# Two-layer conditioned network with S5 state-space, convolution, pooling and MLP stages

A Trainium2 kernel in Tile, and a series of changes to it. Each change is traced through the code, then its result is given.

The kernel runs a first layer in `mixer0` from the pool "pre" and a second stage of MLP, pooling and output work from the pool "main". Matrix products that need more than one float32r pass split each operand into a high and a low part, and TensorE adds three products per pair in PSUM. The eight steps of the state-space part use prepared tiles such as `GT`, `E3`, `Rt`, `O` and `Kt`; VectorE scans the states, and ScalarE copies results out of PSUM. Buffers are tiles with tags, each tag having a fixed number of slots. Tile derives every semaphore from the reads and writes of the tiles, and a tile takes over a slot only after all accesses to the slot's earlier tile.

## The inputs

The reference program's inputs, by name, type and shape:

~~~text
x: float32 [1, 512, 1024]
c: float32 [1, 1024]
ctx: float32 [1, 256, 1024]
c_ctx: float32 [1024]
w_ada: float32 [2, 1024, 6144]
b_ada: float32 [2, 6144]
norm_mix_g: float32 [2, 1024]
norm_mlp_g: float32 [2, 1024]
w_in: float32 [1, 1024, 1536]
w_out: float32 [1, 1024, 1024]
s5_lam_re: float32 [1, 2, 32, 64]
s5_lam_im: float32 [1, 2, 32, 64]
s5_log_step: float32 [1, 2, 32]
s5_b_re: float32 [1, 2, 32, 64, 16]
s5_b_im: float32 [1, 2, 32, 64, 16]
s5_c_re: float32 [1, 2, 32, 16, 64]
s5_c_im: float32 [1, 2, 32, 16, 64]
s5_d: float32 [1, 512]
s5_w_glu: float32 [1, 512, 512]
conv_w: float32 [1, 31, 512]
conv_b: float32 [1, 512]
conv_ln_g: float32 [1, 512]
conv_ln_b: float32 [1, 512]
pool_w: float32 [1, 4, 256, 256]
pool_b: float32 [1, 4, 256]
pool_scale: float32 [1, 1024]
mlp_w1: float32 [2, 1024, 4096]
mlp_w2: float32 [2, 4096, 1024]
final_g: float32 [1024]
~~~

## The kernel

This version passes the check below. Parts that the changes do not touch are left out, as marked.

~~~python
import math
import numpy as np
import concourse.bass as bass
import concourse.tile as tile
from concourse import mybir
F32 = mybir.dt.float32
F32R = mybir.dt.float32r
I32 = mybir.dt.int32
AF = mybir.ActivationFunctionType
OP = mybir.AluOpType
PSUM = bass.MemoryType.PSUM
DRAM = bass.MemoryType.DRAM
D = 1024
L = 512
LC = 256
KT = 8
NG = 32
PH = 16
T = 8
NCH = L // T
NCC = LC // T
NJ = NCH + NCC
FF = 4096
EPS = 1e-6
CONVK = 31
WINS = (2, 4, 8, 16)
NLEV = 7
GQ = 4
NST = NG // GQ
VP = L + 31
X4 = L + 28
SLOT = 544
RING0 = (3, 2, 2)
RING1 = (4, 3, 3)
NTMP = 5
PACE = "000000001201010013323223210322001332222132021330"
ENG = dict(
    wg="VVVV", gl="VVVV", yl="VVVV", ge="S", z="S", ul="VVVVVVVV", ucl="VVVVVVVV", pos="VVVVVVVV", ph="V", bb="V", eb="V",
    g="VVVVVVVVVVVVVVVVVVVVVVVVVVVVVVVVVVVVVVVVVVVVVVVV", e="VVVVVVVVVVVVVVVVVVVVVVVVVVVVVVVVVVVVVVVVVVVVVVVV", o="VVVVVVVVVVVVVVVVVVVVVVVVVVVVVVVVVVVVVVVVVVVVVVVV",
    ra="VVVVVVVVVVVVVVVV", um="VVVVVVVVVVVVVVVVVVVVVVVVVVVVVVVV", ua="VVVVVVVVVVVVVVVVVVVVVVVVVVVVVVVV",
    wv="VVVVVVVV", ln="VVVV", wo="VVVVVVVVVVVVVVVV",
# ... lines 42 to 46 left out
GLT = "mnsc"
WT = "cc"
YB = 1
AT = "c"
WU = "r"
REV = (1,)
CWH = ("h", "h", "h", "wraw")
WSEQ = ("1A", "0A", "0B", "1B")
NT = "m"
ZS = 1
UT = "smsmsmsm"
GTG = "mm"
KTG = "mn"
KQ = "P"
XQ = "P"
OQ = "P"
FOG = 2
FILL0 = ("v0 a3", "", "")
FILL = ("v1", "", "c0 v2 a2", "c1 c2 v3", "a3 y", "c3", "h k a4 n", "w7 z", "g w9 w9")
NREST = (1, 1, 1, 1, 2, 2, 2, 2)
NB = 16
LB = 5
CORD = ((), (), (), (0, 1), (2, 3, 4), (), (), (5, 6, 7))
SLOTS = dict(e=4, r=2, g=2, cv=3)
HALF = (slice(0, L // 2), slice(L // 2, L))
POOLSRC = (slice(0, 264), slice(264, L))
# ... lines 73 to 78 left out
GELU_C = 2.0 * math.sqrt(2.0 / math.pi)
SM = {}
# ... lines 81 to 85 left out
SMW = _o
def body(tc, I, out, dbg=None):
    nc = tc.nc
    V, S, G, PE = nc.vector, nc.scalar, nc.gpsimd, nc.tensor
    dma = nc.sync.dma_start
    def dq(t, i):
        return S.dma_start if t[i % len(t)] == "S" else dma
    def tt(e, o, a, b, op):
        e.tensor_tensor(o, a, b, op=op)
    def mul(e, o, a, b):
        e.tensor_tensor(o, a, b, op=OP.mult)
    def add(e, o, a, b):
        e.tensor_tensor(o, a, b, op=OP.add)
    def sub(e, o, a, b):
        e.tensor_tensor(o, a, b, op=OP.subtract)
    def ts(o, a, s1, op0, s2=None, op1=None):
        if s2 is None:
            V.tensor_scalar(o, a, s1, None, op0=op0)
        else:
            V.tensor_scalar(o, a, s1, s2, op0=op0, op1=op1)
    def stt(o, a, s, b, op0, op1):
        V.scalar_tensor_tensor(o, a, s, b, op0=op0, op1=op1)
    def f(ap):
        return ap.bitcast(F32)
    def E(what, i):
        t = ENG[what]
        return {"V": V, "G": G, "S": S}[t[i % len(t)]]
    def EC(what, i=0):
        return [E(what, 6 * i + k) for k in range(6)]
    def copy(e, o, a):
        if e is S:
            S.activation(o, a, AF.Copy)
        else:
            e.tensor_copy(o, a)
    def split(o_h, o_l, src, eh, el):
        copy(eh, o_h, src)
        sub(el, o_l, src, f(o_h))
    def mm3(ps, wh, wl, xh, xl, first, last):
        PE.matmul(ps, wh, xh, start=first, stop=False)
        PE.matmul(ps, wh, xl, start=False, stop=False)
        PE.matmul(ps, wl, xh, start=False, stop=last)
    with tc.tile_pool(name="persist", bufs=1) as P, tc.tile_pool(name="ps", bufs=1, space=PSUM) as PS:
        nh = P.tile([128, KT, L], F32R, name="nh")
        nl = P.tile([128, KT, L], F32R, name="nl")
        sm = P.tile([128, SMW], F32, name="sm")
        ident = P.tile([128, 128], F32, name="ident")
        ones = P.tile([128, 128], F32, name="ones")
        mod = P.tile([128, 2, 6, KT], F32, name="mod")
        def smv(n):
            o, w = SM[n]
            return sm[:, o:o + w]
# ... lines 137 to 139 left out
        def rsqrt_small(ps_ap, m, n, scale):
            x = P.tile([128, 4], F32, name="rs_x", tag="rs_x", bufs=2)[:m, :n]
            y = P.tile([128, 4], F32, name="rs_y", tag="rs_y", bufs=2)[:m, :n]
            ts(x, ps_ap, scale, OP.mult, EPS, OP.add)
            tt(G, y, x, mhalf[:m, :n], OP.pow)
            return y
        def blocks(ntok):
            nj = -(-ntok // 128)
            while ntok % nj:
                nj += 1
            return nj, ntok // nj
        def bcast_rsqrt(sums, ntok, dim, tag="m"):
            nj, m = blocks(ntok)
            ps = bank("ps_ms", tag)
            for j in range(nj):
                for i, sq in enumerate(sums):
                    PE.matmul(ps[:m, j:j + 1], sq[:, j * m:(j + 1) * m], ones[:, 0:1], start=i == 0,
                              stop=i == len(sums) - 1)
            y = rsqrt_small(ps[:m, :nj], m, nj, 1.0 / dim)
            dg = tmp("dg")[:m, 0:ntok]
            mul(V, dg.rearrange("p (a b) -> p a b", a=nj), ident[:m, None, :m].to_broadcast([m, nj, m]),
                y[:, :, None].to_broadcast([m, nj, m]))
            pr = bank("ps_r", tag)
            PE.matmul(pr[:, :ntok], ones[:m], dg, start=True, stop=True)
            return pr[:, :ntok]
        def bank2(nm):
            return PS.tile([128, 2, 512], F32, name=nm, tag="s2", bufs=1)
        def bank(nm, tag):
            return PS.tile([128, 512], F32, name=nm, tag=tag, bufs=dict(s=2, c=2, m=1, n=1)[tag])
        def tmp(nm, n=512, dt=F32):
            return P.tile([128, 512], dt, name=nm, tag="t", bufs=NTMP)[:, :n]
        def htile(nm, shape):
            return P.tile(shape, F32, name=nm, tag="H", bufs=1)
        dma(sm, I["sm"])
        G.memset(ones, 1.0)
        mhalf = P.tile([128, 4], F32, name="mhalf")
# ... lines 176 to 179 left out
        class Ring:
            def __init__(self, pool, bufs):
                self.pool, self.bufs = pool, bufs
            def raw(self, src, shape):
                w = self.pool.tile([128] + list(shape), F32, name="wraw", tag="wraw", bufs=self.bufs[0])
                dma(w, src)
                return w
            def get(self, src, shape, eh=S, el=V):
                w = self.raw(src, shape)
                wh = self.pool.tile([128] + list(shape), F32R, name="whi", tag="whi", bufs=self.bufs[1])
                wl = self.pool.tile([128] + list(shape), F32R, name="wlo", tag="wlo", bufs=self.bufs[2])
                copy(eh, wh, w)
                a, b, c = (x if len(shape) == 2 else x.rearrange("p a b c d -> p (a b) c d") for x in (wl, w, wh))
                n = a.shape[1]
                for i in range(0, n, n // (2 if el is G else 1)):
                    sl = slice(i, i + n // (2 if el is G else 1))
                    sub(el, a[:, sl], b[:, sl], f(c[:, sl]))
                return wh, wl
        posr = smv("posr").rearrange("p (d r) -> p d r", d=4)
        posc = smv("posc").rearrange("p (d r) -> p d r", d=4)
        def load_x(t, src):
            for d0 in range(0, KT, 2):
                dma(t[:, d0:d0 + 2], I[src][:, d0:d0 + 2])
        def add_pos(e, t, d):
            hv = t[:, d].rearrange("p (r c) -> p r c", r=8)
            pe = posr[:, d, :, None] if d < 4 else posc[:, d - 4, None, :]
            add(e, hv, hv, pe.to_broadcast([128, 8, 64]))
        def add_pos_k(e, t, d):
            hv = t[:, d].rearrange("p (k r m) -> p k r m", k=T, r=8)
            if d < 4:
                pe = posr[:, d, None, :, None]
            else:
                pe = posc[:, d - 4].rearrange("p (m k) -> p k m", k=T)[:, :, None, :]
            add(e, hv, hv, pe.to_broadcast([128, T, 8, 8]))
# ... lines 214 to 225 left out
        def norm_scale(h, tk, a, b):
            n = tk.stop - tk.start
            R = bcast_rsqrt(sumsq(h, tk), n, D)
            for d in range(KT):
                t = tmp("tn", n)
                stt(t, h[:, d, tk], a(d), R, OP.mult, OP.mult)
                yield d, t, b(d)
        def split_shift(o_h, o_l, t, b):
            S.activation(o_h, t, AF.Identity, bias=b)
            stt(o_l, t, b, f(o_h), OP.add, OP.subtract)
        def mlp_norm(h, l, tk):
            for d, t, b in norm_scale(h, tk, lambda d: mod[:, l, 4, d:d + 1], lambda d: mod[:, l, 3, d:d + 1]):
                split_shift(nh[:, d, tk], nl[:, d, tk], t, b)
        def out_proj(ring, h, d, parts, tk, tags="sc"):
            n = tk.stop - tk.start
            ps = bank("ps_o", tags[d % 2])[:, :n]
            for part in parts:
                wh, wl = ring.get(I["wout"][d, part], [4, 128], el=E("wo", 2 * d + part))
                for kt in range(4):
                    x = 4 * part + kt
                    mm3(ps, wh[:, kt], wl[:, kt], nh[:, x, tk], nl[:, x, tk],
                        part == parts[0] and kt == 0, part == parts[-1] and kt == 3)
            stt(h[:, d, tk], ps, mod[:, 0, 2, d:d + 1], h[:, d, tk], OP.mult, OP.add)
        def mixer0(P0):
            ring = Ring(P0, RING0)
            PG = P0.tile([128, NST, 4, GQ, T], F32, name="PG")
            PO = P0.tile([128, NST, 4, GQ, T], F32, name="PO")
            ph = P0.tile([128, 2, NLEV, NG], F32, name="ph")
            R8 = P0.tile([128, NG], F32, name="R8")
            EB = P0.tile([128, 2, NG, NB], F32, name="EB")
            Bb = P0.tile([128, NST, 3, GQ, PH], F32, name="Bb")
            Cc = P0.tile([128, NST, 3, GQ, PH], F32, name="Cc")
            dsk = P0.tile([PH, NG], F32, name="dsk")
            sd = P0.tile([128, GQ, 15 * PH], F32, name="sd")
            stage = sd[0:PH]
            Dd = sd[32:32 + PH].rearrange("p a b -> p (a b)")[:, 0:NG * PH].rearrange("p (q h) -> p q h", h=PH)
            S2 = P0.tile([128, KT, 32], F32, name="S2")
            sel = P0.tile([128, 32], F32, name="sel")
            def w4(nm, tag, dt=F32, n=512):
                w = dict(cv=SLOT, g=1024, r=2 * GQ * NJ).get(tag, 512)
                return P0.tile([128, w], dt, name=nm, tag=tag, bufs=SLOTS[tag])[:, :n]
            lre = P0.tile([128, NG], F32, name="lre")
            lim = P0.tile([128, NG], F32, name="lim")
            lst = P0.tile([128, NG], F32, name="lst")
            dma(lst, I["lst"])
            dma(lre, I["lam"][:, 0])
            x0 = htile("x0", [128, KT, L])
            load_x(x0, "xK")
            ctx = P0.tile([128, KT, LC], F32, name="ctx", tag="A")
            G.memset(S2, 0.0)
            cs = P0.tile([128, 2, KT], F32, name="cs")
            cT = smv("c").rearrange("p (v k) -> p v k", v=2)
            S.activation(cs, cT, AF.Sigmoid)
            mul(V, S2[:, :, 0:2].rearrange("p k v -> p v k"), cT, cs)
            V.tensor_reduce(sel, ident.rearrange("p (j r) -> p r j", j=4), axis=mybir.AxisListType.X, op=OP.add)
            def ada_half(src):
                w = w4("wah", "g", n=1024).rearrange("p (k m) -> p k m", m=128)
                for i in range(2):
                    dma(w[:, 4 * i:4 * i + 4], src[:, 4 * i:4 * i + 4])
                return [w[:, k] for k in range(KT)]
            def ada_full(src):
                w = ring.raw(src, [KT, 128])
                return [w[:, k] for k in range(KT)]
            def ada_pe(srcs, ld, tag="n"):
                n = len(srcs)
                ws = [l(src) for l, src in zip(ld, srcs)]
                def go():
                    ps = bank("ps_ada", tag)
                    for i, w in enumerate(ws):
                        for kt in (0, 2, 4, 6, 1, 3, 5, 7):
                            j = kt // 2
                            PE.matmul(ps[32 * j:32 * j + 32, i * 128:i * 128 + 128], S2[:, kt, :], w[kt],
                                      start=kt % 2 == 0, stop=kt % 2 == 1, tile_position=(0, 32 * j))
                    a = P0.tile([128, 256], F32, name="ada", tag="ada", bufs=1)[:, :n * 128]
                    copy(S, a, ps[:, 0:n * 128])
                    p2 = ps[:, 256:256 + 2 * n]
                    for i in range(n):
                        PE.matmul(p2[:, 2 * i:2 * i + 2], a[:, i * 128:i * 128 + 128], sel[:, 0:2], start=True, stop=True)
                    return p2.rearrange("p (m v) -> p m v", v=2)
                return go
            scr = P0.tile([128, NG * 128], F32, name="scr", tag="U")
            used = [0]
            def small(n=NG, dt=F32):
                r = scr[:, used[0]:used[0] + n]
                used[0] += n
                return r.bitcast(dt) if dt is not F32 else r
            sx = P0.tile([128, 2, L], F32, name="sx", tag="ysb")
            Rs = [small(L), small(LC)]
            def norm_x():
                for d in range(KT):
                    add_pos_k(E("pos", d), x0, d)
                    if d < 2:
                        S.activation(sx[:, d], x0[:, d], AF.Square)
                    else:
                        q = w4("sq", "cv")
                        S.activation(q, x0[:, d], AF.Square)
                        add(V, sx[:, d % 2], sx[:, d % 2], q)
                add(V, sx[:, 0], sx[:, 0], sx[:, 1])
                copy(S, Rs[0], bcast_rsqrt([sx[:, 0]], L, D))
            def norm_c():
                qs = []
                for d in range(0, KT, 2):
                    q = w4("sq", "cv")
                    S.activation(q.rearrange("p (a b) -> p a b", a=2), ctx[:, d:d + 2], AF.Square)
                    if qs:
                        add(V, qs[0], qs[0], q)
                    qs.append(q)
                add(V, qs[0][:, 0:LC], qs[0][:, 0:LC], qs[0][:, LC:2 * LC])
                copy(S, Rs[1], bcast_rsqrt([qs[0][:, 0:LC]], LC, D))
            Br_, Bi_ = (P0.tile([128, NG * PH], F32, name="Bx", tag="K2", bufs=2) for _ in range(2))
            u2 = bank2("ux")
            ux = [bank("ux", "s"), bank("ux", "s"), u2[:, 0], u2[:, 1]]
            uc = [bank("uc", "c") for _ in range(2)]
            ab = P0.tile([128, KT, 2, 2], F32, name="ab")
            adas, wus = {}, {}
            def u_load(d):
                adas[d] = ada_pe([I["wada0"][d, 0], I["wada0"][d, 1]], (ada_half, ada_full))
                wus[d] = w4("wu", WU[d % len(WU)])
                dma(wus[d], I["win_u"][d])
                if d == 0:
                    dma(ctx, I["ctxT"])
                if d == 2:
                    dma(lim, I["lam"][:, 1])
                    dma(Br_, I["B"][:, 0])
                    dma(Bi_, I["B"][:, 1])
                if d == 3:
                    dma(Cc, I["C"])
                    dma(dsk, I["dsk"])
            def u_ada(d):
                p2 = adas[d]()
                bd = bada[:, 0].rearrange("p (m d) -> p m d", d=KT)[:, 0:2, d, None].to_broadcast([128, 2, 2])
                add(V, ab[:, d], p2, bd)
                ts(ab[:, d, 1], ab[:, d, 1], 1.0, OP.add, gv[:, 0, d:d + 1], OP.mult)
            whl = {}
            def u_mod(src, R, n, d, v, oh, ol, el):
                t = tmp("tn", n)
                stt(t, src, ab[:, d, 1, v:v + 1], R, OP.mult, OP.mult)
                split_shift(oh, ol, t, ab[:, d, 0, v:v + 1])
            def u_mm(xh, xl, d, dst):
                wh, wl = whl[d]
                for i, ps in enumerate(dst):
                    ks = slice(128 * i, 128 * i + 128)
                    PE.matmul(ps, xh[:, ks], wh, start=d == 0, stop=False)
                    PE.matmul(ps, xh[:, ks], wl, start=False, stop=False)
                    PE.matmul(ps, xl[:, ks], wh, start=False, stop=d == KT - 1)
            def w_step(d):
                if d in (0, 1):
                    w = P0.tile([128, 2, GQ, T + 2, PH], F32R, name="wuhl", tag="O", bufs=2).rearrange("p r q t h -> p (r q t h)")
                    whl[d] = w[:, 0:512], w[:, 512:1024]
                else:
                    whl[d] = w4("wuh", "e", F32R), w4("wul", "e", F32R)
                split(*whl[d], wus[d], S, V)
            def x_step(d):
                u_mod(x0[:, d], Rs[0], L, d, 0, nh[:, d], nl[:, d], E("ul", d))
                u_mm(nh[:, d], nl[:, d], d, ux)
            def c_step(d):
                c2 = w4("c2", "cv", F32R)
                ch, cl = c2[:, 0:LC], c2[:, LC:2 * LC]
                u_mod(ctx[:, d], Rs[1], LC, d, 1, ch, cl, E("ucl", d))
                u_mm(ch, cl, d, uc)
            def expm(x, n, e_out, em_out):
# ... lines 387 to 389 left out
                V.tensor_copy(kf, ki)
                stt(fr, kf, -LN2H, x, OP.mult, OP.add)
                stt(fr, kf, -LN2L, fr, OP.mult, OP.add)
                ts(p, fr, 1.0 / math.factorial(7), OP.mult)
                for i in range(6, 0, -1):
                    stt(p, p, 1.0 / math.factorial(i), fr, OP.add, OP.mult)
                ts(ki, kf, 127.0, OP.add, 8388608.0, OP.mult)
                s = f(ki)
                if e_out is not None:
                    stt(e_out, p, 1.0, s, OP.add, OP.mult)
                if em_out is not None:
                    ts(em_out, s, -1.0, OP.add)
                    mul(V, p, p, s)
                    add(V, em_out, em_out, p)
            def cmul(e, orr, oi, ar, ai, br, bi, t):
                mul(e[0], orr, ar, br)
                mul(e[1], t, ai, bi)
                sub(e[2], orr, orr, t)
                mul(e[3], oi, ar, bi)
                mul(e[4], t, ai, br)
                add(e[5], oi, oi, t)
            dt_, a2, ea, em = small(), small(2 * NG), small(2 * NG), small(2 * NG)
            PW = small(2 * (T + 1) * NG).rearrange("p (r k q) -> p r k q", r=2, q=NG)
            def discretise():
# ... lines 414 to 417 left out
                expm(a2, 2 * NG, ea, em)
                V.tensor_copy(R8, ea[:, NG:2 * NG])
                NA = 2 * NG
                ang, mi, mf, z, sn, co, cm1 = (small(NA, dt) for dt in (F32, I32, F32, F32, F32, F32, F32))
# ... lines 422 to 424 left out
                V.tensor_copy(mf, mi)
                stt(ang, mf, -PI2A, ang, OP.mult, OP.add)
                stt(ang, mf, -PI2B, ang, OP.mult, OP.add)
                stt(ang, mf, -PI2C, ang, OP.mult, OP.add)
                ts(ang, ang, 0.5, OP.mult)
                mul(V, z, ang, ang)
                ts(sn, z, 1.0 / math.factorial(13), OP.mult)
                for i in (11, 9, 7, 5, 3):
                    stt(sn, sn, (-1.0) ** ((i - 1) // 2) / math.factorial(i), z, OP.add, OP.mult)
                stt(sn, sn, 1.0, ang, OP.add, OP.mult)
                ts(co, z, 1.0 / math.factorial(12), OP.mult)
                for i in (10, 8, 6, 4, 2):
                    stt(co, co, (-1.0) ** (i // 2) / math.factorial(i), z, OP.add, OP.mult)
                ts(co, co, 1.0, OP.add)
                stt(ph[:, 1, 0:2].rearrange("p a b -> p (a b)"), sn, 2.0, co, OP.mult, OP.mult)
                stt(cm1, sn, -2.0, sn, OP.mult, OP.mult)
                ts(ph[:, 0, 0:2].rearrange("p a b -> p (a b)"), cm1, 1.0, OP.add)
                tph = small(2 * NG).rearrange("p (a b) -> p a b", a=2)
                for lv in range(2, LB + 2):
                    r, i = ph[:, 0, lv - 1], ph[:, 1, lv - 1]
                    mul(V, tph, ph[:, :, lv - 1], ph[:, :, lv - 1])
                    stt(ph[:, 1, lv], r, 2.0, i, OP.mult, OP.mult)
                    sub(V, ph[:, 0, lv], tph[:, 0], tph[:, 1])
                for ri, x in enumerate((co, sn)):
                    copy(S, EB[:, ri, :, 0], x[:, NG:NA])
                lmr, lmi = small(), PW[:, 1, 1]
                G.memset(PW[:, 0, 0], 1.0)
                G.memset(PW[:, 1, 0], 0.0)
                mul(V, lmr, em[:, 0:NG], ph[:, 0, 0])
                add(V, lmr, lmr, cm1[:, 0:NG])
                mul(V, lmi, ea[:, 0:NG], ph[:, 1, 0])
                mul(V, PW[:, 0, 1], ea[:, 0:NG], ph[:, 0, 0])
                n = 1
                tpw = small(4 * NG)
                while n < T:
                    pr, pi = (PW[:, x, n][:, None, :].to_broadcast([128, n, NG]) for x in (0, 1))
                    cmul([V] * 6, PW[:, 0, n + 1:2 * n + 1], PW[:, 1, n + 1:2 * n + 1], PW[:, 0, 1:n + 1],
                         PW[:, 1, 1:n + 1], pr, pi, tpw[:, :n * NG].rearrange("p (a b) -> p a b", a=n))
                    n *= 2
# ... lines 464 to 475 left out
                mul(V, cfi, cfi, den)
                def rows(o, ks, lo, sg):
                    for r, x, a in ((0, 0, 1.0), (1, 0, 1.0), (2, 1, sg), (3, 1, -sg)):
                        S.activation(o[lo:lo + 64, :, r], PW[lo:lo + 64, x, ks, :].rearrange("p k (s q) -> p s q k", q=GQ),
                                     AF.Copy, scale=a)
# ... lines 481 to 484 left out
            def discretise_b(cfr, cfi):
                mul(V, Dd, ident[0:PH, None, 0:PH].to_broadcast([PH, NG, PH]), dsk[:, :, None].to_broadcast([PH, NG, PH]))
                def bc(ap):
                    return ap.rearrange("p (s q) -> p s q", q=GQ)[:, :, :, None].to_broadcast([128, NST, GQ, PH])
                def gh(t):
                    return t.rearrange("p (s q h) -> p s q h", q=GQ, h=PH)
                t = gh(w4("tb", "cv")[:, :512])
                cmul(EC("bb"), Bb[:, :, 0], Bb[:, :, 1], gh(Br_), gh(Bi_), bc(cfr), bc(cfi), t)
                copy(S, Bb[:, :, 2], Bb[:, :, 0])
                S.activation(Cc[:, :, 1], Cc[:, :, 1], AF.Copy, scale=-1.0)
            def phases():
                te = small(NG * NB // 2)
                n, lv = 1, 1
                while n < NB:
                    pr, pi = (ph[:, x, lv, :, None].to_broadcast([128, NG, n]) for x in (0, 1))
                    cmul(EC("eb"), EB[:, 0, :, n:2 * n], EB[:, 1, :, n:2 * n], EB[:, 0, :, 0:n], EB[:, 1, :, 0:n], pr, pi,
                         te[:, 0:NG * n].rearrange("p (q m) -> p q m", q=NG))
                    n *= 2
                    lv += 1
            def step_params(st):
                qs = slice(GQ * st, GQ * st + GQ)
                if st % 3 == 2:
                    O = hslice(2 * CWN, 2 * OW).rearrange("p (r q t h) -> p r q t h", r=2, q=GQ, t=T + 2)
                    Kt = hslice(2 * CWN + 2 * OW, GQ * T * PH)
                else:
                    O = P0.tile([128, 2, GQ, T + 2, PH], F32, name="O", tag="O", bufs=2)
                    Kt = P0.tile([128, GQ * T * PH], F32, name="Kt", tag="K2", bufs=2)
                Kt = Kt.rearrange("p (q m) -> p q m", q=GQ)
                full4 = [128, 2 * GQ, T, PH]
                def pairmul(o, P4, X3, t):
                    p = P4[:, st].rearrange("p r q k -> p (r q) k")
                    x = X3[:, st].rearrange("p r q h -> p (r q) h")
                    for out, i, j in ((o, 0, 0), (t, 2 * GQ, GQ)):
                        mul(V, out, p[:, i:i + 2 * GQ, :, None].to_broadcast(full4), x[:, j:j + 2 * GQ, None, :].to_broadcast(full4))
                    add(V, o, o, t)
                def v4(t):
                    return t.rearrange("p (q k h) -> p q k h", q=2 * GQ, k=T)
                gg = w4("gg", "g", n=1024)
                pairmul(v4(gg), PG, Bb, v4(w4("tg", "g", n=1024)))
                GT = P0.tile([128, GQ, 2, 128], F32, name="GT", tag="GT", bufs=1)
                for qp in range(GQ // 2):
                    ps = bank("ps_g", GTG[qp])
                    for q2 in range(2):
                        for ri in range(2):
                            qq = qp * 2 + q2
                            PE.transpose(ps[:, (q2 * 2 + ri) * 128:(q2 * 2 + ri + 1) * 128],
                                         gg[:, (ri * GQ + qq) * 128:(ri * GQ + qq + 1) * 128], ident)
                    copy(S, GT[:, qp * 2:qp * 2 + 2].rearrange("p a b c -> p (a b c)"), ps)
                E3 = P0.tile([128, 3, GQ, NJ], F32, name="E3", tag="E3", bufs=2)
                te = w4("te", "g")
                mid = NJ // 2
                na = mid // NB - 1
                copy(S, E3[:, 0:2, :, mid:mid + NB], EB[:, :, qs])
                full = [128, GQ, na, NB]
                pr, pi = (ph[:, x, LB:LB + na, qs].rearrange("p a q -> p q a")[:, :, :, None].to_broadcast(full) for x in (0, 1))
                er, ei = (EB[:, x, qs, None, :].to_broadcast(full) for x in (0, 1))
                cmul(EC("e", st), *(t[:, :, mid + NB:NJ].rearrange("p q (a b) -> p q a b", a=na) for t in (E3[:, 0], E3[:, 1])), er, ei,
                     pr, pi, te[:, 0:GQ * na * NB].rearrange("p (q a b) -> p q a b", q=GQ, a=na))
                copy(S, E3[:, 0:3:2, :, mid - 1::-1], E3[:, 0:2, :, mid:NJ])
                S.activation(E3[:, 1, :, mid - 1::-1], E3[:, 1, :, mid:NJ], AF.Copy, scale=-1.0)
                S.activation(E3[:, 2, :, mid:NJ], E3[:, 1, :, mid:NJ], AF.Copy, scale=-1.0)
                Rt = P0.tile([128, 2, GQ, NJ], F32, name="Rt", tag="Rt", bufs=1)
                G.memset(Rt[:, :, :, 0:1], 0.0)
                copy(S, Rt[:, :, :, 1:NJ], R8[:, None, qs, None].to_broadcast([128, 2, GQ, NJ - 1]))
                om = O.rearrange("p r q t h -> p (r q) t h")
                pairmul(om[:, :, 1:T + 1], PO, Cc, v4(w4("to", "g", n=1024)))
                for lo, x in ((0, 0), (64, T + 1)):
                    copy(S, om[lo:lo + 64, :, x], Cc[lo:lo + 64, st, 0:2].rearrange("p r q h -> p (r q) h"))
                kf, kb = bank("ps_k", KTG[0]), bank("ps_k", KTG[1])
                for qq in range(GQ):
                    q = GQ * st + qq
                    for lo, ps, t0 in ((0, kf, 0), (64, kb, 2)):
                        for ri in range(2):
                            PE.matmul(ps[32 * qq:32 * qq + PH, 0:T * PH],
                                      Bb[lo:lo + 64, st, ri, qq],
                                      O[lo:lo + 64, ri, qq, t0:t0 + T].rearrange("p a b -> p (a b)"), start=ri == 0,
                                      stop=ri == 1, tile_position=(lo, 32 * qq))
                n = (T - 1) * PH
                for qq in range(GQ):
                    r = slice(32 * qq, 32 * qq + PH)
                    copy(S, stage[:, qq, 0:n], kb[r, 0:n])
                    copy(S, stage[:, qq, n:], kf[r, 0:T * PH])
                    add(V, stage[:, qq, n:n + PH], stage[:, qq, n:n + PH], kb[r, n:n + PH])
                add(V, stage[:, :, n:n + PH], stage[:, :, n:n + PH], Dd[:, qs])
                for k in range(T):
                    dq(KQ, k)(Kt[16 * k:16 * k + 16], stage[:, :, PH * k:PH * k + T * PH])
                return dict(O=O, Kt=Kt, GT=GT, E3=E3, Rt=Rt)
            def step_main(st, W, ysb):
                q0 = GQ * st
                pv = bank2("ps_v")
                for ri in range(2):
                    ps = pv[:, ri]
                    for qq in range(GQ):
                        o = ps[:, qq * NJ:(qq + 1) * NJ]
                        g = W["GT"][:, qq, ri]
                        PE.matmul(o[0:64], g[:, 0:64], U[:, q0 + qq, 0:NJ], start=True, stop=True, tile_position=(0, 0))
                        PE.matmul(o[64:128], g[:, 64:128], U[:, q0 + qq, 127:31:-1], start=True, stop=True,
                                  tile_position=(0, 64))
                def flat(x):
                    return x.rearrange("p r q j -> p r (q j)")
                E3 = flat(W["E3"])
                n = GQ * NJ
                pair = [128, 2, n]
                v = pv[:, :, 0:n]
                rr, tv = (w4(x, "r", n=2 * n).rearrange("p (r m) -> p r m", r=2) for x in ("rr", "tv"))
                mul(V, rr, v, E3[:, 0, None].to_broadcast(pair))
                mul(V, tv, v[:, ::-1], E3[:, 1:3])
                add(V, rr, rr, tv)
                rf = rr.rearrange("p r m -> p (r m)")
                V.tensor_tensor_scan(rf, W["Rt"].rearrange("p r q j -> p (r q j)"), rf, initial=0.0, op0=OP.mult, op1=OP.add)
                js = slice(NCC - 1, NJ - 1)
                r4 = rr.rearrange("p r (q j) -> p r q j", q=GQ)
                x, y, sc = (w4(nm, "e").rearrange("p (r q j) -> p r q j", r=2, q=GQ) for nm in ("ua", "ub", "sc"))
                mul(V, x, r4[:, :, :, js], W["E3"][:, 0, None, :, js].to_broadcast([128, 2, GQ, NCH]))
                mul(V, y, r4[:, ::-1, :, js], W["E3"][:, 2:0:-1, :, js])
                add(V, x, x, y)
                copy(S, sc[0:64], x[0:64])
                copy(S, sc[64:128, :, :, NCH - 1::-1], x[64:128])
                sc = sc[:, 0], sc[:, 1]
                ps = bank("ps_y", "s")
                for i in range(GQ // 2):
                    for x in range(3):
                        for gh in range(2):
                            qq = i * 2 + gh
                            lh = (U[:, q0 + qq, NCC:NJ], sc[0][:, qq], sc[1][:, qq])[x]
                            rh = (W["Kt"][:, qq], W["O"][:, 0, qq, 1:T + 1].rearrange("p a b -> p (a b)"),
                                  W["O"][:, 1, qq, 1:T + 1].rearrange("p a b -> p (a b)"))[x]
# ... lines 612 to 615 left out
                S.activation(ysb[:, :, i0:i0 + ni].rearrange("p k i h -> p i k h"),
                             ps[:, 0:ni * 128].rearrange("p (i k h) -> p i k h", i=ni, k=T), AF.Copy)
            ges = []
            def y_out(bb, ysb):
                xs = [w4("yx", "e"), w4("yx", "e")]
# ... lines 621 to 629 left out
                for gh in range(2):
                    x = xs[gh]
                    t = w4("ge", "e") if bb else P0.tile([128, 512], F32, name="ge", tag="ge", bufs=2)
# ... lines 633 to 659 left out
            def conv(j, vp):
# ... lines 661 to 663 left out
                CW = hslice(j % 2 * CWN, CWN) if CWH[j] == "h" else P0.tile([128, CWN], F32, name="CW", tag=CWH[j], bufs=RING0[0])
                CW = CW.rearrange("p (a b c) -> p a b c", a=4, b=8)
# ... lines 666 to 675 left out
            def conv_norm(cacc):
# ... lines 677 to 694 left out
                R = bcast_rsqrt([s2], L, 512, NT)
# ... lines 696 to 704 left out
            def gt_tile():
                return P0.tile([128, GQ * 256], F32R, name="gw", tag="GT", bufs=1)[:, 0:512]
            def glu_load():
                for j in range(4):
                    w = ring.raw(I["wglu"][j], [4, 128]).rearrange("p a b -> p (a b)")
                    if j % 2 == 0:
                        g2 = w4("gw", "g", F32R, 1024)
                    wh = g2[:, j % 2 * 512:j % 2 * 512 + 512]
                    wl = gt_tile() if j == 3 else w4("gw", "cv", F32R)
                    split(wh, wl, w, S, E("wg", j))
                    gw.append([t.rearrange("p (a b) -> p a b", a=4) for t in (wh, wl)])
            def glu_gate():
                pss = [bank("ps_gl", GLT[j]) for j in range(4)]
                def mms(j, ks, terms, first, last):
                    wh, wl = gw[j]
                    for k in ks:
                        for i, t in enumerate(terms):
                            PE.matmul(pss[j], wl[:, k] if t == "l" else wh[:, k], nl[:, k] if t == "x" else nh[:, k],
                                      start=first and k == ks[0] and i == 0, stop=last and k == ks[-1] and i == len(terms) - 1)
                for j in range(4):
                    mms(j, (0, 1), "hlx", True, False)
                for j in range(4):
                    mms(j, (2, 3), "hl", False, False)
                for j in range(4):
                    mms(j, (2, 3), "x", False, True)
                    sg = w4("glu", "e")
                    S.activation(sg, pss[j], AF.Sigmoid)
                    mul(V, ges[j], ges[j], sg)
                for j in range(4):
                    y = ges[j]
                    split(nh[:, j], nl[:, j], y, S, E("gl", j))
            QS = []
            u_load(0)
            u_ada(0)
            norm_x()
            u_load(1)
            w_step(0)
# ... lines 742 to 760 left out
            Z = P0.tile([96, NG, T, PH], F32, name="Z", tag="A")
            U = P0.tile([128, NG, 128], F32, name="U", tag="U")
# ... lines 763 to 782 left out
            CWN = 4 * 8 * 32
            OW = GQ * (T + 2) * PH
            def hslice(o, n):
                return hx[:, o:o + n]
            cvt = P0.tile([128, 4 * X4 + 4 * L], F32, name="cvt", tag="A")
            x4 = cvt[:, 0:4 * X4].rearrange("p (c t) -> p c t", c=4)
            cw = smv("cw").rearrange("p (j x) -> p j x", j=4)
            def ada_rest(m, d):
                p2 = ada_pe([I["wada0b"][m - 2, d], I["wada0b"][m - 2, d + 1]], (ada_full, ada_full), AT)()
                add(V, mod[:, 0, m, d:d + 2], p2[:, :, 0], bada[:, 0, m * KT + d:m * KT + d + 2])
# ... lines 793 to 829 left out
            for st in range(NST):
                if st % (NST // 2) == 0:
                    ysbs.append(P0.tile([128, T, 8, PH], F32, name="ysb", tag=("ysb", "ysb2")[st * 2 // NST if YB == 2 else 0]))
# ... lines 833 to 840 left out
        with tc.tile_pool(name="pre", bufs=1) as P0:
            EPOS = (V, G, V, G, V, G, V, G)
            h, oparts = mixer0(P0)
        with tc.tile_pool(name="main", bufs=1, reuse_waits="tile") as M:
            crow = M.tile([128, D], F32, name="crow", tag="junk")
            csil = M.tile([128, D], F32, name="csil", tag="csil")
# ... lines 847 to 855 left out
            def ada_dve(l, m, d, idx):
                w = ring.raw(I["wadaT"][idx], [D])
                junk = M.tile([128, D], F32, name="junk", tag="junk", bufs=1)
                r = M.tile([128, 1], F32, name="adr", tag="adr", bufs=4)
                V.scalar_tensor_tensor(junk, w, 1.0, csil, op0=OP.mult, op1=OP.mult, accum_out=r)
                ts(mod[:, l, m, d:d + 1], r, bada[:, l, m * KT + d:m * KT + d + 1], OP.add)
            def take(pace=list(PACE)):
                for _ in range(int(pace.pop(0)) if pace else len(jobs)):
                    if jobs:
                        jobs.pop(0)()
            def big(nm, shape, dt=F32R):
                return M.tile([128, 8 * 528], dt, name=nm, tag=nm[:2], bufs=2)[:, 0:math.prod(shape)].rearrange(
                    "p (%s) -> p %s" % ((" ".join("abcdef"[:len(shape)]),) * 2),
                    **dict(zip("abcdef", shape)))
            hid = {}
            def up(l, q, tk=slice(0, L), el="w"):
# ... lines 872 to 875 left out
                for i in range(8):
# ... lines 877 to 880 left out
                    t = M.tile([128, 512], F32, name="rl", tag="rl", bufs=3)[:, :n]
# ... lines 882 to 888 left out
            def down(l, q, tk=slice(0, L), el="w"):
                n = tk.stop - tk.start
                hh, hl = hid[q]
                for d in range(KT):
                    wh, wl = ring.get(I["w2"][l, q, d], [8, 128], el=E(el, d))
                    ps = bank("ps_2", "sc"[d % 2])[:, :n]
                    for i in range(8):
                        mm3(ps, wh[:, i], wl[:, i], hh[:, i, tk], hl[:, i, tk], i == 0, i == 7)
                    stt(h[:, d, tk], ps, mod[:, l, 5, d:d + 1], h[:, d, tk], OP.mult, OP.add)
                    take()
            def run(l, order):
                for fn, q in order:
                    fn(l, q)
                    if fn is down:
                        del hid[q]
            def fin_sc(l, m, gi):
                ts(mod[:, l, m], mod[:, l, m], 1.0, OP.add)
                mul(V, mod[:, l, m], mod[:, l, m], gv[:, gi])
            gs = M.tile([128, 2, KT], F32, name="gs")
            def fin_pool():
                mul(V, gs[:, 0], mod[:, 1, 2], smv("psc"))
                mul(V, gs[:, 1], gs[:, 0], smv("pb"))
# ... lines 911 to 921 left out
            PWT = (("junk", "csil"), ("pw0", "pw1"))
            pw = []
            for i in range(2):
                w = ring.raw(I["pw"][2 * i:2 * i + 2].rearrange("g p m k c -> p g m k c"), [2, 2, 2, 128])
                pw.append([M.tile([128, 2, 2, 2, 128], F32R, name="pw", tag=t, bufs=1) for t in PWT[i]])
                split(*pw[i], w, S, V)
            xps = M.tile([128, KT, 288], F32, name="xps")
            G.memset(xps[:, :, 8:16], 0.0)
            G.memset(xps[:, :, 280:288], 0.0)
            def pool_half(x):
                src, tk = POOLSRC[x], HALF[x]
                n, ns = tk.stop - tk.start, src.stop - src.start
                for d, t, b in norm_scale(h, src, lambda d: mod[:, 1, 1, d:d + 1], lambda d: mod[:, 1, 0, d:d + 1]):
# ... lines 935 to 945 left out
                    while w < win:
                        width -= w
                        nxt = M.tile([128, 272], F32, name="xs", tag="xs", bufs=3)[:, :width]
# ... lines 949 to 955 left out
                    if ne:
                        tm = M.tile([128, 8], F32, name="pe", tag="pe", bufs=2)[:, :ne]
# ... lines 958 to 986 left out
            for tk in HALF:
# ... lines 988 to 992 left out
                R = bcast_rsqrt(sums, n, D)
# ... lines 994 to 997 left out
EDGE = {0: (0, 0, 0), 1: (1, 3, 0), 2: (4, 8, 0), 3: (11, 19, 0)}
def edge(gi, side, n, cnt):
    base = EDGE[gi][side]
    return cnt[:, base:base + n]
def edge_table():
    tab = np.zeros(32, np.float32)
    for gi, win in enumerate(WINS):
        left = win // 2
        right = win - 1 - left
        for t in range(left):
            tab[EDGE[gi][0] + t] = 1.0 / (min(t + right, L - 1) - max(t - left, 0) + 1)
        for i in range(right):
            t = L - right + i
            tab[EDGE[gi][1] + i] = 1.0 / (min(t + right, L - 1) - max(t - left, 0) + 1)
    return tab
def pos_tables():
    quarter = D // 4
    omega = (1.0 / (10000.0 ** (np.arange(quarter, dtype=np.float32) / quarter))).astype(np.float32)
    def emb(n):
        ang = np.arange(n, dtype=np.float32)[:, None] * omega[None, :]
        e = np.concatenate([np.sin(ang), np.cos(ang)], axis=-1).astype(np.float32)
        return np.ascontiguousarray(e.T.reshape(4, 128, n).transpose(1, 0, 2)).reshape(128, 4 * n)
    return emb(8), emb(64)
def layout(inp):
    a = {k: np.asarray(v) for k, v in inp.items()}
    X = {}
    def feat(v):
        return v.reshape(-1, 128).T
# ... lines 1026 to 1055 left out
    def lanes(v):
        return v[0][:, perm].transpose(0, 2, 1).reshape(128, NG)
# ... lines 1058 to 1060 left out
    def bl(v):
        return v[0][:, perm].transpose(0, 2, 1, 3).reshape(128, NG * PH)
    def cl(v):
        return v[0][:, perm].transpose(0, 3, 1, 2).reshape(128, NG, PH)
    X["B"] = np.stack([bl(a["s5_b_re"]), bl(a["s5_b_im"])], axis=1)
    C = [cl(a[n]).reshape(128, NST, GQ, PH) for n in ("s5_c_re", "s5_c_im")]
# ... lines 1067 to 1073 left out
def kernel(**inputs):
# ... lines 1075 to 1078 left out
    X = layout(inputs)
    arrays, aps = {}, {}
    for name, v in X.items():
        arrays[f"in_{name}"] = v
        aps[name] = nc.dram_tensor(f"in_{name}", v.shape, mybir.dt.from_np(v.dtype), kind="ExternalInput").ap()
    o = nc.dram_tensor("out_0", (128, KT, L), F32, kind="ExternalOutput").ap()
# ... lines 1085 to 1090 left out
~~~

## The check

Each version is built for the chip and then run in the instruction-level simulator with its race detector on. The run must end, and the outputs must be finite and agree with the reference within bounds. A version can fail by a data race (a PSUM bank conflict among them), a semaphore race, a deadlock, NaN or inf, wrong values, a read of memory that it has not written, or a refusal by the build. The simulator fills memory that was never written with NaN and refuses most reads of bytes that still belong to an earlier tile. Tile gives a tile its slot at its first write; tiles of one tag take their slots in the order in which the code first writes them, while other ready work may be reordered; a deadlock over slots is found when the kernel is built.

## Change 1, to the kernel above

~~~diff
--- before.py
+++ after.py
@@ -32,7 +32,7 @@
 SLOT = 544
 RING0 = (3, 2, 2)
 RING1 = (4, 3, 3)
-NTMP = 5
+NTMP = 6
 PACE = "000000001201010013323223210322001332222132021330"
 ENG = dict(
     wg="VVVV", gl="VVVV", yl="VVVV", ge="S", z="S", ul="VVVVVVVV", ucl="VVVVVVVV", pos="VVVVVVVV", ph="V", bb="V", eb="V",
@@ -279,10 +279,12 @@
             mul(V, S2[:, :, 0:2].rearrange("p k v -> p v k"), cT, cs)
             V.tensor_reduce(sel, ident.rearrange("p (j r) -> p r j", j=4), axis=mybir.AxisListType.X, op=OP.add)
             def ada_half(src):
-                w = w4("wah", "g", n=1024).rearrange("p (k m) -> p k m", m=128)
+                r = []
                 for i in range(2):
-                    dma(w[:, 4 * i:4 * i + 4], src[:, 4 * i:4 * i + 4])
-                return [w[:, k] for k in range(KT)]
+                    w = w4("wah", "g")
+                    dma(w.rearrange("p (k m) -> p k m", m=128), src[:, 4 * i:4 * i + 4])
+                    r += [w[:, k * 128:k * 128 + 128] for k in range(4)]
+                return r
             def ada_full(src):
                 w = ring.raw(src, [KT, 128])
                 return [w[:, k] for k in range(KT)]
@@ -333,14 +335,13 @@
                 add(V, qs[0][:, 0:LC], qs[0][:, 0:LC], qs[0][:, LC:2 * LC])
                 copy(S, Rs[1], bcast_rsqrt([qs[0][:, 0:LC]], LC, D))
             Br_, Bi_ = (P0.tile([128, NG * PH], F32, name="Bx", tag="K2", bufs=2) for _ in range(2))
-            u2 = bank2("ux")
-            ux = [bank("ux", "s"), bank("ux", "s"), u2[:, 0], u2[:, 1]]
+            ux = [bank("ux", "s") for _ in range(4)]
             uc = [bank("uc", "c") for _ in range(2)]
             ab = P0.tile([128, KT, 2, 2], F32, name="ab")
             adas, wus = {}, {}
             def u_load(d):
                 adas[d] = ada_pe([I["wada0"][d, 0], I["wada0"][d, 1]], (ada_half, ada_full))
-                wus[d] = w4("wu", WU[d % len(WU)])
+                wus[d] = w4("wu", "e")
                 dma(wus[d], I["win_u"][d])
                 if d == 0:
                     dma(ctx, I["ctxT"])
@@ -543,9 +544,9 @@
                 copy(S, E3[:, 0:3:2, :, mid - 1::-1], E3[:, 0:2, :, mid:NJ])
                 S.activation(E3[:, 1, :, mid - 1::-1], E3[:, 1, :, mid:NJ], AF.Copy, scale=-1.0)
                 S.activation(E3[:, 2, :, mid:NJ], E3[:, 1, :, mid:NJ], AF.Copy, scale=-1.0)
-                Rt = P0.tile([128, 2, GQ, NJ], F32, name="Rt", tag="Rt", bufs=1)
-                G.memset(Rt[:, :, :, 0:1], 0.0)
-                copy(S, Rt[:, :, :, 1:NJ], R8[:, None, qs, None].to_broadcast([128, 2, GQ, NJ - 1]))
+                Rt = P0.tile([128, GQ, NJ], F32, name="Rt", tag="Rt", bufs=1)
+                G.memset(Rt[:, :, 0:1], 0.0)
+                copy(S, Rt[:, :, 1:NJ], R8[:, qs][:, :, None].to_broadcast([128, GQ, NJ - 1]))
                 om = O.rearrange("p r q t h -> p (r q) t h")
                 pairmul(om[:, :, 1:T + 1], PO, Cc, v4(w4("to", "g", n=1024)))
                 for lo, x in ((0, 0), (64, T + 1)):
@@ -590,8 +591,9 @@
                 mul(V, rr, v, E3[:, 0, None].to_broadcast(pair))
                 mul(V, tv, v[:, ::-1], E3[:, 1:3])
                 add(V, rr, rr, tv)
-                rf = rr.rearrange("p r m -> p (r m)")
-                V.tensor_tensor_scan(rf, W["Rt"].rearrange("p r q j -> p (r q j)"), rf, initial=0.0, op0=OP.mult, op1=OP.add)
+                for ri in range(2):
+                    V.tensor_tensor_scan(rr[:, ri], W["Rt"].rearrange("p q j -> p (q j)"), rr[:, ri], initial=0.0, op0=OP.mult,
+                                         op1=OP.add)
                 js = slice(NCC - 1, NJ - 1)
                 r4 = rr.rearrange("p r (q j) -> p r q j", q=GQ)
                 x, y, sc = (w4(nm, "e").rearrange("p (r q j) -> p r q j", r=2, q=GQ) for nm in ("ua", "ub", "sc"))
~~~

The change takes all four `ux` banks from tag "s", moves `wus` to tag "e", splits `ada_half` into two tiles, shares one `Rt` between two scans and sets `NTMP` to 6. Two things are to be checked: whether the slots of tag "s" can serve four `ux` sums open until `d == KT - 1`, and whether the slots of tag "e" can serve `wus` beside `whl`.

`ux = [bank("ux", "s") for _ in range(4)]` makes four one-bank tiles, and `bank` gives tag "s" two slots. `u_mm` writes them in the order `i` = 0 to 3, with `start=d == 0` and `stop=d == KT - 1`, so each sum takes matmuls for `d` = 0 to 7. `ux[0]` and `ux[1]` fill both slots. The first matmul into `ux[2]` waits for one of them, which stays held at least until its matmuls for `d` = 7 have run.

Those matmuls need `whl[7]`. `whl[0]` and `whl[1]` lie in tag "O"; `whl[2]` to `whl[7]` are twelve tiles for the four slots of "e", where each `wus[d]` also holds a slot until `split` has read it. Every `whl[d]` also feeds `ux[2]` and `ux[3]`, so no pair is released. Even without `wus`, `whl[4]` would find no slot.

The circle closes: `ux[2]` waits for `ux[0]` or `ux[1]`, these for `whl[7]`, that for the "e" slots of `whl[2]`, and those for matmuls into `ux[2]`. The build stops in a deadlock.

Verdict: it deadlocks.

Result: the version deadlocked.

~~~text
DeadlockException: Deadlock detected!
Tile Rt_1181 (needed by I-1182, InstMemset from kernel.py::548) is waiting for a slot of tag 'Rt' (without tag= or offset=, a tile's tag is its name) of pool 'pre' (bufs=1); all of that tag's slots are held by Rt_955.
Tile wuh_509 (needed by I-511, InstActivation from kernel.py::117) is waiting for a slot of tag 'e' of pool 'pre' (bufs=4); all of that tag's slots are held by wu_301, wu_484, wuh_328, wul_329.
Tile O_923 (needed by I-962, InstActivation from kernel.py::117) is waiting for a slot of tag 'O' (without tag= or offset=, a tile's tag is its name) of pool 'pre' (bufs=2); all of that tag's slots are held by wuhl_199, wuhl_276.
Tile ux_111 (needed by I-212, InstMatmult from kernel.py::369) is waiting for a slot of tag 's' of pool 'ps' (bufs=2); all of that tag's slots are held by ux_109, ux_110.
[cut]
~~~

## Change 2, to the kernel above

~~~diff
--- before.py
+++ after.py
@@ -369,11 +369,7 @@
                     PE.matmul(ps, xh[:, ks], wl, start=False, stop=False)
                     PE.matmul(ps, xl[:, ks], wh, start=False, stop=d == KT - 1)
             def w_step(d):
-                if d in (0, 1):
-                    w = P0.tile([128, 2, GQ, T + 2, PH], F32R, name="wuhl", tag="O", bufs=2).rearrange("p r q t h -> p (r q t h)")
-                    whl[d] = w[:, 0:512], w[:, 512:1024]
-                else:
-                    whl[d] = w4("wuh", "e", F32R), w4("wul", "e", F32R)
+                whl[d] = w4("wuh", "e", F32R), w4("wul", "e", F32R)
                 split(*whl[d], wus[d], S, V)
             def x_step(d):
                 u_mod(x0[:, d], Rs[0], L, d, 0, nh[:, d], nl[:, d], E("ul", d))
~~~

The change makes `w_step` place the high and low weight parts of every `d`, including 0 and 1, in tag "e" instead of using tag "O" for the first two. Two things are to be checked: whether `c_step(0)` and `c_step(1)` can finish with `whl` without waiting on a later "e" tile, and whether each "e" tile holds the whole 512-column part that `u_mm` reads.

`whl[0]` and `whl[1]` now make four tiles, which fill the four slots of "e", and `whl[2]` comes next. Apart from `split` itself, the readers of `whl[0]` are the `u_mm` calls of `x_step(0)` and `c_step(0)`. `c_step(0)` takes `ctx`, `ab[:, 0]`, `Rs[1]`, a `c2` of tag "cv", a `tn` of tag "t" and the two `uc` banks. A `tn` written earlier by an `x_step` is emptied by `split_shift` into `nh` and `nl`, which reads no `whl`, nor do the steps that make `ab` and `Rs`. So `c_step(0)` becomes ready while the `split` into `whl[2]` waits, may be ordered ahead of it, and with `x_step(0)`, which needs no later weight either, releases the pair. By the same dependencies each later pair waits only for readers of earlier pairs, so no circle forms.

In `w4`, `.get(tag, 512)` gives 512 columns for "e", and `n=512` keeps them all. The "O" tile supplied `w[:, 0:512]` and `w[:, 512:1024]`, two parts of the same width. `wus[d]` has 512 columns, and each `ux` or `uc` bank has 512, so `u_mm` reads complete parts and the sums are unchanged.

Verdict: it passes the check.

Result: the version passed the check.

## Change 3, to the kernel above

This one passes the check and is taken as given; later changes start from it.

~~~diff
--- before.py
+++ after.py
@@ -32,7 +32,7 @@
 SLOT = 544
 RING0 = (3, 2, 2)
 RING1 = (4, 3, 3)
-NTMP = 5
+NTMP = 6
 PACE = "000000001201010013323223210322001332222132021330"
 ENG = dict(
     wg="VVVV", gl="VVVV", yl="VVVV", ge="S", z="S", ul="VVVVVVVV", ucl="VVVVVVVV", pos="VVVVVVVV", ph="V", bb="V", eb="V",
@@ -543,9 +543,9 @@
                 copy(S, E3[:, 0:3:2, :, mid - 1::-1], E3[:, 0:2, :, mid:NJ])
                 S.activation(E3[:, 1, :, mid - 1::-1], E3[:, 1, :, mid:NJ], AF.Copy, scale=-1.0)
                 S.activation(E3[:, 2, :, mid:NJ], E3[:, 1, :, mid:NJ], AF.Copy, scale=-1.0)
-                Rt = P0.tile([128, 2, GQ, NJ], F32, name="Rt", tag="Rt", bufs=1)
-                G.memset(Rt[:, :, :, 0:1], 0.0)
-                copy(S, Rt[:, :, :, 1:NJ], R8[:, None, qs, None].to_broadcast([128, 2, GQ, NJ - 1]))
+                Rt = P0.tile([128, GQ, NJ], F32, name="Rt", tag="Rt", bufs=1)
+                G.memset(Rt[:, :, 0:1], 0.0)
+                copy(S, Rt[:, :, 1:NJ], R8[:, qs][:, :, None].to_broadcast([128, GQ, NJ - 1]))
                 om = O.rearrange("p r q t h -> p (r q) t h")
                 pairmul(om[:, :, 1:T + 1], PO, Cc, v4(w4("to", "g", n=1024)))
                 for lo, x in ((0, 0), (64, T + 1)):
@@ -590,8 +590,9 @@
                 mul(V, rr, v, E3[:, 0, None].to_broadcast(pair))
                 mul(V, tv, v[:, ::-1], E3[:, 1:3])
                 add(V, rr, rr, tv)
-                rf = rr.rearrange("p r m -> p (r m)")
-                V.tensor_tensor_scan(rf, W["Rt"].rearrange("p r q j -> p (r q j)"), rf, initial=0.0, op0=OP.mult, op1=OP.add)
+                for ri in range(2):
+                    V.tensor_tensor_scan(rr[:, ri], W["Rt"].rearrange("p q j -> p (q j)"), rr[:, ri], initial=0.0, op0=OP.mult,
+                                         op1=OP.add)
                 js = slice(NCC - 1, NJ - 1)
                 r4 = rr.rearrange("p r (q j) -> p r q j", q=GQ)
                 x, y, sc = (w4(nm, "e").rearrange("p (r q j) -> p r q j", r=2, q=GQ) for nm in ("ua", "ub", "sc"))
~~~

## Change 4, on top of change 3

~~~diff
--- before.py
+++ after.py
@@ -369,11 +369,7 @@
                     PE.matmul(ps, xh[:, ks], wl, start=False, stop=False)
                     PE.matmul(ps, xl[:, ks], wh, start=False, stop=d == KT - 1)
             def w_step(d):
-                if d in (0, 1):
-                    w = P0.tile([128, 2, GQ, T + 2, PH], F32R, name="wuhl", tag="O", bufs=2).rearrange("p r q t h -> p (r q t h)")
-                    whl[d] = w[:, 0:512], w[:, 512:1024]
-                else:
-                    whl[d] = w4("wuh", "e", F32R), w4("wul", "e", F32R)
+                whl[d] = w4("wuh", "e", F32R), w4("wul", "e", F32R)
                 split(*whl[d], wus[d], S, V)
             def x_step(d):
                 u_mod(x0[:, d], Rs[0], L, d, 0, nh[:, d], nl[:, d], E("ul", d))
~~~

The change removes the special case in `w_step` that put `whl[0]` and `whl[1]` in tag "O", so every `d` uses two tiles of tag "e". Two things are to be checked: whether the "e" slots held by `whl[0]` and `whl[1]` can be freed by `x_step` and `c_step` before `w_step(2)` needs them, and whether `u_mm` reads the same split weights for every `d`.

Tag "e" has four slots in `SLOTS`, and `whl[0]` with `whl[1]` uses all four. In `u_mm` each bank takes three matmuls per `d`: twelve over the four `ux` banks and six over the two `uc` banks, so eighteen matmuls read `whl[0]`. All six sums have PSUM at once: two "s" slots, the two banks of `u2`, and two "c" slots. None of the eighteen has an operand in `whl[2]`; their other inputs are `nh`, `nl` and `c2`, which `u_mod` builds through a `tn` of tag "t" from `x0` or `ctx`, `ab`, and `Rs`, reading no `whl`. While the `split` for `d` = 2 waits, its source stays in `wus[2]` of tag "r", and the ready matmuls may pass it. They free two "e" slots, `whl[2]` takes them, and the same step repeats up to `d` = 7.

`split(*whl[d], wus[d], S, V)` is the same call for every `d`. ScalarE copies `wus[d]` into the F32R high part, and VectorE subtracts that part from `wus[d]` to form the low part. Both tiles have 512 columns, the width of the former slices of the "O" tile, so every product keeps its operands.

Verdict: it passes the check.

Result: the version passed the check.
